# A change to a kernel

A Trainium2 kernel in raw Bass. Each change is traced through the code before it is run; then its result is given, and at the end why.

## The inputs

From the reference program:

~~~python
D_MODEL = 1024
BATCH = 1
SEQ = 512
DEPTH = 2
HEAD_DIM = 64
A_HEADS = 6
A_PAIRS = ((128, 1), (512, 4), (2048, 16))
B_HEADS = 4
B_QK_DIM = 32
B_V_DIM = 2 * B_QK_DIM
C_HEADS = 6
C_Q_LORA = 256
C_KV_LORA = 128
C_NOPE = 64
C_ROPE = 32
C_V = 64
ROPE_THETA = 10000.0
MIX_WIDTH = (A_HEADS + B_HEADS + C_HEADS) * HEAD_DIM
A_COLS = 3 * A_HEADS * HEAD_DIM
B_COLS = B_HEADS * (2 * 2 * B_QK_DIM + B_V_DIM)
C_COLS = C_Q_LORA + C_KV_LORA + C_ROPE
IN_COLS = A_COLS + B_COLS + C_COLS
NUM_BUCKETS = 32
MAX_DISTANCE = 2048
BIAS_HEADS = A_HEADS + B_HEADS
FF_DIM = -(-8 * D_MODEL // (3 * 256)) * 256
Q_BLOCK = 128
DEEPNORM_ALPHA = (2 * DEPTH) ** 0.25
DEEPNORM_BETA = (8 * DEPTH) ** -0.25
LN_EPS = 1e-5
LATENT_EPS = 1e-6
SUBLN_EPS = 1e-5
DEPTH_2 = 1
GRID_W = 64
CTX_LEN = 256
RET_HEADS = 4
RET_QK_DIM = 256
RET_V_DIM = 512
RET_CHUNK = 128
CONV_DIM = D_MODEL
CONV_WIDTH = 31
D_FF = 2816
ROPE_BASE = 10000.0
EPS = 1e-6
N_MOD = 9
RET_QK_W = RET_HEADS * RET_QK_DIM
def setup_inputs(seed=0):
    out = dict(first_inputs(seed))
    for name, value in second_inputs(seed + 1).items():
        if name != "x":
            out[name + "_2"] = value
    return out
def setup_inputs(seed=0):
    import zlib
    import numpy as np
    out = dict(_drawn_inputs(seed))
    spreads = {}
    factors = {'q_norm_g': 6.09, 'kv_norm_g': 3.589}
    for name, (base, spread) in spreads.items():
        noise = np.random.default_rng([zlib.crc32(name.encode()), seed]).standard_normal(out[name].shape)
        drawn = base * np.exp(spread * noise) if base else spread * noise
        out[name] = __import__('jax').numpy.asarray(drawn.astype(out[name].dtype))
    for name, factor in factors.items():
        out[name] = (out[name] * factor).astype(out[name].dtype)
    return out
~~~

## The kernel

This version passes the check below. Parts that the changes do not touch are left out, as marked.

~~~python
import math
from contextlib import ExitStack
import numpy as np
import concourse.bass as bass
from concourse import mybir
F32 = mybir.dt.float32
F32R = mybir.dt.float32r
ALU = mybir.AluOpType
ACT = mybir.ActivationFunctionType
ADD, SUB, MUL, MAX, MIN = ALU.add, ALU.subtract, ALU.mult, ALU.max, ALU.min
D = 1024
S = 512
SC = 256
DEPTH = 2
FF = 2816
ALPHA = (2 * DEPTH) ** 0.25
HIDDEN = [range(0, 6), range(6, 12), range(12, 17), range(17, 22)]
# ... lines 18 to 24 stand in the diff
VOFF = {}
NVEC = 0
for _name, _n in VECS:
    VOFF[_name] = NVEC
    NVEC += _n
def cols(first, n):
    return [range(first + 128 * i, first + 128 * i + 128) for i in range(n)]
def weight_plan():
# ... lines 33 to 49 stand in the diff
        t = cols(0, 6)
        for i in range(3):
            panel(("qkA", i), "w_in", l, range(8), t[2 * i:2 * i + 2])
# ... lines 53 to 69 left out
        vn = []
        for h in range(0, 6, 2):
            vn.append(list(range(128 * h + 64, 128 * h + 128)) + list(range(128 * h + 192, 128 * h + 256)))
# ... lines 73 to 81 stand in the diff
        for i in range(2):
            panel(("v", h, i), "w_in_2", 0, range(4 * i, 4 * i + 4), cols(2048 + 512 * h, 4))
        panel(("cv", 2 * h), "w_in_2", 0, range(8), [cols(6144 + 256 * h, 1)[0], cols(7168 + 256 * h, 1)[0]])
# ... lines 85 to 91 left out
    for f in range(0, 8, 2):
        panel(("gb", f), "w_in_2", 0, range(8), cols(9216 + 128 * f, 2))
    for f in range(0, 8, 2):
# ... lines 95 to 101 stand in the diff
        assert p["blocks"] <= 16
        p["at"] = at
        at += p["blocks"] * 128 * 128
    return plan, at
def lay_weights(inputs):
    plan, size = weight_plan()
    out = np.zeros(size, np.float32)
    for p in plan:
        srcs = p["src"] if isinstance(p["src"], tuple) else (p["src"],) * len(p["tiles"])
        view = out[p["at"]:p["at"] + p["blocks"] * 16384].reshape(128, len(p["ks"]), len(p["tiles"]), 128)
        k0, nk = p["ks"][0], len(p["ks"])
        for t, (src, cs) in enumerate(zip(srcs, p["tiles"])):
            w = inputs[src][p["layer"]][128 * k0:128 * (k0 + nk)]
            pad = sum(c < 0 for c in cs)
            if isinstance(cs, range):
                part = w[:, cs[0]:cs[-1] + 1]
            else:
                part = w[:, np.asarray(cs[pad:])]
# ... lines 120 to 158 left out
class Lane:
    def __init__(self, sem):
        self.sem, self.n, self.ops, self.seen = sem, 0, [], {}
    def wait(self, tokens):
        for t in tokens:
            if t is None or t == ():
                continue
            if isinstance(t, list):
                self.wait(t)
            elif self.seen.get(id(t[0]), 0) < t[1]:
                self.seen[id(t[0])] = t[1]
                self.ops.append(("wait", t[0], t[1]))
    def run(self, op, w, signal=True):
        self.wait(w)
# ... lines 173 to 176 left out
        self.ops.append(("op", op, self.sem, 1))
        return (self.sem, self.n)
    def last(self):
        return (self.sem, self.n)
    def replay(self, eng):
        for o in self.ops:
            if o[0] == "wait":
# ... lines 184 to 188 left out
class Slot:
    def __init__(self, ap):
        self.ap, self.tokens, self.taken = ap, [], False
    @property
    def free(self):
        return self.tokens
    @free.setter
    def free(self, tokens):
        self.tokens, self.taken = tokens, False
class Ring:
    def __init__(self, slots):
        self.slots, self.i = [x if isinstance(x, Slot) else Slot(x) for x in slots], 0
    def next(self):
        for _ in self.slots:
            s = self.slots[self.i % len(self.slots)]
            self.i += 1
            if not s.taken:
                break
        assert not s.taken
        s.taken = True
        return s
def build(nc, a, out, stop=None):
    plan, _ = weight_plan()
# ... lines 212 to 214 left out
    with ctx:
        def sb(name, shape, kb, dt=F32):
            return nc.alloc_sbuf_tensor_at(name, shape, dt, offset=base + int(kb * KB))
        def sem(name):
            return ctx.enter_context(nc.semaphore(name))
        PE, AC, VE, GP, SP = (Lane(sem("s_" + n)) for n in ("pe", "act", "dve", "pool", "sp"))
        banks = [ctx.enter_context(nc.psum_tensor(f"ps{i}", [128, 512], F32)) for i in range(8)]
        PB = Ring([b[:, :] for b in banks[:4]])
        OB = Ring([b[:, :] for b in banks[4:]])
        AB = Ring(PB.slots + OB.slots[:2])
        ZB = Ring(OB.slots[2:])
        def act(o, i, func, w, scale=1.0, bias=0.0, accum=None):
            if accum is None:
                return AC.run(lambda e: e.activation(o, i, func, bias=bias, scale=scale), w)
            return AC.run(lambda e: e.activation(o, i, func, bias=bias, scale=scale, accum_out=accum), w)
        def copy(L, o, i, w):
            if L is AC:
                return act(o, i, ACT.Copy, w)
            return L.run(lambda e: e.tensor_copy(o, i), w)
        def tt(o, x, y, op, w, L=VE):
            return L.run(lambda e: e.tensor_tensor(o, x, y, op), w)
        def ts(o, x, s1, op0, w, s2=None, op1=None, L=VE):
            if op1 is None:
                return L.run(lambda e: e.tensor_scalar(o, x, s1, None, op0), w)
            return L.run(lambda e: e.tensor_scalar(o, x, s1, s2, op0, op1), w)
        def stt(o, x, s, y, op0, op1, w):
            return VE.run(lambda e: e.scalar_tensor_tensor(out=o, in0=x, scalar=s, in1=y, op0=op0, op1=op1), w)
        def recip(o, i, w):
            return VE.run(lambda e: e.reciprocal(o, i), w)
        def mm(o, l, r, start, stop, w=(), signal=False):
            return PE.run(lambda e: e.matmul(o, l, r, start=start, stop=stop), w, signal)
        def mm3(o, l, r, start, stop, w=(), signal=False):
            mm(o, l[0], r[0], start, False, w)
            mm(o, l[0], r[1], False, False)
            return mm(o, l[1], r[0], False, stop, signal=signal)
        def dma(L, o, i, w, s, n):
            L.wait(w)
            L.ops.append(("op", lambda e: e.dma_start(o, i), s, 16))
            return (s, 16 * n)
        def raw(ap):
            return ap.bitcast(F32)
        def split(o, i, w):
            t = copy(AC, o[0], i, w)
            return tt(o[1], i, raw(o[0]), SUB, [t, w])
# ... lines 259 to 264 left out
        X = sb("X", [128, 8, 512], 48)
        A1 = (sb("A1h", [128, 8, 512], 64, F32R), sb("A1l", [128, 8, 512], 80, F32R))
        mats = sb("mats", [128, 512], 96)
        ident, flip, ones, half = (mats[:, 128 * i:128 * i + 128] for i in range(4))
        vec = sb("vec", [128, NVEC], 98)
        small = sb("small", [128, 416], 100)
        R = 101.75
        def v(name, i=0, n=1):
            return vec[:, VOFF[name] + i:VOFF[name] + i + n]
        sm_at = [0]
        def sm(n=1):
            sm_at[0] += n
            assert sm_at[0] <= 416
            return small[:, sm_at[0] - n:sm_at[0]]
        s_ld = [sem(f"s_ld{i}") for i in range(12)]
        s_w = [sem(f"s_w{i}") for i in range(2)]
# ... lines 281 to 285 left out
        stream = [p for p in plan if not p["raw"]]
        mods = [p for p in plan if p["raw"]]
        made = []
        def w_panel(q, buf, slot, s, n):
            w = q["blocks"] * 128
            src = bass.AP(wd.tensor, q["at"], [[w, 128], [1, w]])
            p = Panel()
            p.load = dma(SP, buf[:, 0:w], src, slot.free, s, n)
            p.n, p.nt, p.key, p.raw, p.buf = w, len(q["tiles"]), q["key"], q["raw"], buf
            return p
# ... lines 296 to 310 left out
        at = [0]
        def w_take(key):
            i = at[0]
            at[0] += 1
            assert stream[i]["key"] == key, (stream[i]["key"], key)
            w_prep(i)
            w_prep(i + 1)
            return made[i]
        def w_block(p, k, t, n=1):
            o = (k * p.nt + t) * 128
            if p.raw:
                return p.buf[:, o:o + 128 * n]
            return whi[p.i % 2][:, o:o + 128 * n], wlo[p.i % 2][:, o:o + 128 * n]
        def w_done(p, tok):
            hl[p.i % 2].free = [tok]
            w_load(p.i + 2)
        class Op:
            def __init__(self, pair, n):
                self.pair, self.n, self.tok = pair, n, [None] * 32
                self.read = []
            def at(self, k, lo=0, hi=None):
                hi = self.n if hi is None else hi
                return self.pair[0][:, k, lo:hi], self.pair[1][:, k, lo:hi]
        def product(bank, p, t, op, k0=0, w=(), cs=None):
            nk = p.n // 128 // p.nt
            o = bank.ap[:, 0:op.n] if cs is None else bank.ap[:, cs:cs + op.n]
            tok = None
            for k in range(nk):
                tok = mm3(o, w_block(p, k, t), op.at(k0 + k), k == 0, k == nk - 1,
                          [p.ready, bank.free, op.tok[k0 + k], w] if k == 0 else [op.tok[k0 + k]], k == nk - 1)
            return tok
        def product2(p, op, tiles=(0, 1), order=None):
            order = list(range(p.n // 128 // p.nt)) if order is None else order
            bs = [PB.next() for _ in tiles]
            toks = [None, None]
            for n, k in enumerate(order):
                for i, t in enumerate(tiles):
                    b, last = bs[i], n == len(order) - 1
                    toks[i] = mm3(b.ap[:, 0:op.n], w_block(p, k, t), op.at(k), n == 0, last,
                                  [p.ready, b.free if n == 0 else None, op.tok[k]], last)
            return bs, toks
        def tokens(p, accs, op, k0, k1, cstart):
            tok = None
            for k in range(k0, k1):
                for st, b in enumerate(accs):
                    n = 128 * p.nt
# ... lines 357 to 363 stand in the diff
            return dma(GP, o, i, [], s_ld[nld[0] - 1], 1)
        w_load(0)
        s_x = [sem(f"s_x{i}") for i in range(4)]
# ... lines 367 to 370 left out
        T0 = R + 22
# ... lines 372 to 375 left out
        t_mats = ld(mats[:, :], a["mats"])
        t_vec = ld(vec[:, :], a["vec"])
# ... lines 378 to 383 left out
        eps5, eps6, warm = sm(), sm(), sm()
# ... lines 385 to 388 left out
        for l in range(DEPTH):
# ... lines 390 to 395 left out
            t_nlam.append(ts(nl, df, -LAM_INIT[l], ADD, [t]))
            nlam.append(nl)
            t_sbl.append(ts(sg, v("subln", l), 1.0 - LAM_INIT[l], MUL, [t_vec]))
# ... lines 399 to 410 stand in the diff
        hk = sb("hk", [128, 10, 512], T0 + 18)
        for i in range(2):
            b = PB.next()
# ... lines 414 to 416 left out
        s_g = sem("s_g")
# ... lines 418 to 420 left out
        t_tb = [None] * 10 + [t_caus]
# ... lines 422 to 428 left out
        TMP = None
        RS = None
        def scratch(kb, name):
            nonlocal TMP, RS
            T = sb("tmp_" + name, [128, 4, 512], kb)
            TMP = Ring([T[:, i, :] for i in range(3)])
            RS = Slot(T[:, 3, :])
            hand_over()
            for s in TMP.slots + [RS]:
                s.free = [fence]
        fence = []
        def hand_over():
# ... lines 441 to 456 stand in the diff
                for _ in range(n):
                    c, s_, tok, q = self.wait.pop(0)
                    self.t = mm(self.b.ap[:, 0:self.n], ones, s_, c == 0, c == self.nch - 1,
                                [self.b.free if c == 0 else None, tok, t_mats], True)
# ... lines 461 to 466 stand in the diff
            b = (bank or PB).next()
            t = None
            for i, s in enumerate(srcs):
# ... lines 470 to 472 left out
        def square_sum(srcs, toks, n, lhs=None, bank=None):
# ... lines 474 to 481 left out
            return b, t
        def rstd(b, t, n, count, eps):
            act(warm, eps5, ACT.Sqrt, [t_e5])
# ... lines 485 to 515 stand in the diff
                ta = stt(q.ap[:, 0:n], src[:, c, 0:n], sc(c), RS.ap[:, 0:n], MUL, MUL, [t, t_sc, q.free])
                if sh is None:
                    op.tok[c] = split(op.at(c), q.ap[:, 0:n], [ta, w])
                else:
# ... lines 520 to 613 stand in the diff
                    for op, hid, add in streams:
                        bs, tb_ = product2(p, hid)
                        for i in range(2):
# ... lines 617 to 631 left out
        VC = sb("VC", [128, 4, 384], 64)
        LQ = (sb("LQh", [128, 2, 512], T0 + 30, F32R), sb("LQl", [128, 2, 512], T0 + 34, F32R))
        LK = (sb("LKh", [128, 1, 512], T0 + 38, F32R), sb("LKl", [128, 1, 512], T0 + 40, F32R))
        KR = sb("KR", [128, 512], T0 + 42)
        PP = sb("PP", [128, 4, 512], T0 + 44)
        PT = sb("PT", [128, 2, 13, 128], T0 + 52)
        HA = sb("HA", [128, 3, 512], T0 + 65)
        LR = HA[:, 1:3, :]
        HID = (sb("HIDh", [128, 6, 512], T0, F32R), sb("HIDl", [128, 6, 512], T0 + 12, F32R))
# ... lines 641 to 646 stand in the diff
            opA1.tok[c] = split(opA1.at(c), X[:, c, :], [x_tok[c]])
        evac_flip = [0]
        def copy_out(o, i, w):
# ... lines 650 to 653 left out
        for l in range(DEPTH):
# ... lines 655 to 666 left out
            for n in range(3):
                p = w_take(("qkA", n))
                bs, tb_ = product2(p, opA1)
# ... lines 670 to 684 left out
            def scores(qk, i):
                qap, kap, toks = qk
# ... lines 687 to 869 left out
            t_qc, t_kc, t_vc = [None] * 6, [None] * 6, [None] * 4
            def kcol(h):
                return KC[h // 3][:, h % 3, :]
            def third_kind():
                p = w_take(("uq",))
                sc = 96 ** -0.5
                for h in range(6):
# ... lines 877 to 881 left out
                    tv = stt(q2.ap[64:96, :], b.ap[64:96, :], -sc, rope[64:96, 0, :], MUL, MUL, [t, ta, q2.free])
# ... lines 883 to 898 left out
                for s4 in range(4):
# ... lines 900 to 902 left out
                    t_vc[s4] = copy_out(VC[:, s4, :], b.ap[:, 0:384], [t, over])
                    b.free = [t_vc[s4]]
                    yield
# ... lines 906 to 918 stand in the diff
                for i in range(2):
                    b, t = bs[i], tb_[i]
                    xt_[f + i] = stt(X[:, f + i, :], X[:, f + i, :], ALPHA, b.ap, MUL, ADD, [t, x_tok[f + i]])
                    b.free = [xt_[f + i]]
                    total.push(f + i, xt_[f + i])
# ... lines 924 to 934 stand in the diff
                    op.tok[c] = split_plus(op.at(c), q.ap, v("ln", g0 + 8 + c), [ta, read])
                    q.free = [op.tok[c]]
# ... lines 937 to 943 stand in the diff
            sil = Ring([SIL[:, i, :] for i in range(2)])
            for s_ in sil.slots:
                s_.free = [fence]
            acc_tok = list(h_tok)
            def add_first(f, b, t, g):
                if g == 0:
                    acc_tok[f] = stt(X[:, f, :], X[:, f, :], ALPHA, b.ap, MUL, ADD, [t, acc_tok[f], opN.tok[f]])
# ... lines 951 to 983 stand in the diff
            t = tt(la, la, dec, MAX, [t])
            t = act(la, la, ACT.Exp, [t], scale=-1.0)
            t = ts(lb, la, 2.0, ADD, [t])
# ... lines 987 to 993 left out
            t = tt(lc, lc, la, MUL, [t])
            tmn = ts(ld_, dec, 0.0, MIN, [t_vec])
            t = stt(lg, lc, -2.0, ld_, MUL, ADD, [t, tmn])
# ... lines 997 to 1019 stand in the diff
                xa[f] = stt(X[:, f, :], b.ap, gain[:, f:f + 1], X[:, f, :], MUL, ADD, [t, xa[f], tg])
                return xa[f]
# ... lines 1022 to 1035 stand in the diff
            for s_ in TMP.slots + [RS]:
                s_.free = [fence, t_spill]
            O_ = sb("O_", [128, 4, 512], 48)
            DT = sb("DT", [128, 896], R)
            DC = sb("DC", [128, 640], R + 3.5)
            YR = sb("YR", [128, 8, 512], R + 24)
# ... lines 1042 to 1052 left out
            XT = sb("XT", [128, 896], R + 100.25)
            RP = sb("RP", [128, 144], R + 103.75)
            s_c2 = sem("s_c2")
# ... lines 1056 to 1066 left out
            s_cv = [sem(f"s_cv{i}") for i in range(2)]
            t_cv = [None] * 8
# ... lines 1069 to 1120 left out
            for h in range(HEADS):
# ... lines 1122 to 1219 left out
                for c in range(4):
# ... lines 1221 to 1224 left out
                    tv = tt(q.ap, q.ap, O_[:, c, :], MUL, [ta, t_o[c]])
# ... lines 1226 to 1257 left out
            SGB = sb("SGB", [128, 8, 512], R + 40)
            CV = sb("CV", [128, 8, 512], R + 56)
            YO = (sb("YOh", [128, 8, 512], R + 72, F32R), sb("YOl", [128, 8, 512], R + 88, F32R))
            scratch(R, "d")
            for s_ in TMP.slots + [RS]:
                s_.free = [fence]
            s_cr = sem("s_cr")
            t_cvr = dma(GP, CV[:, :, :], a["scv"], [t_cv, fence], s_cr, 1)
# ... lines 1266 to 1287 stand in the diff
                for i in range(2):
                    b, t = bs[i], tb_[i]
                    c = f + i
# ... lines 1291 to 1316 stand in the diff
            s_out = sem("s_out")
            t_fin = [dma(SP, out[:, c, :], X[:, c, :], [x_tok[c]], s_out, c + 1) for c in range(8)][-1]
        SP.wait([t_fin])
        block = ctx.enter_context(nc.Block())
        @block.sync
        def _(eng):
            SP.replay(eng)
        @block.gpsimd
        def _(eng):
            GP.replay(eng)
        @block.scalar
        def _(eng):
            AC.replay(eng)
        @block.tensor
        def _(eng):
            PE.replay(eng)
        @block.vector
        def _(eng):
# ... lines 1335 to 1340 left out
    def put(name, cols_, at=0):
# ... lines 1342 to 1349 left out
    for name, src, n in (("nf1", "norm_ffn1_2", 8), ("nmix", "norm_mix_2", 8), ("nf2", "norm_ffn2_2", 8),
                         ("gn", "ret_gn_w_2", 16), ("convb", "conv_b_2", 8), ("clnw", "conv_ln_w_2", 8),
                         ("clnb", "conv_ln_b_2", 8)):
# ... lines 1353 to 1365 left out
def kernel(**inputs):
# ... lines 1367 to 1373 left out
    aps["scv"] = nc.dram_tensor("scv", (128, 8, 512), F32).ap()
# ... lines 1375 to 1379 left out
~~~

## The check

Each version is built for the chip and then run in the instruction-level simulator with its race detector on. The run must end, and the outputs must be finite and agree with the reference within bounds. A version can fail by a data race, a semaphore race, a deadlock, NaN or inf, wrong values, a read of memory that it has not written, or a refusal by the build. The simulator fills memory that was never written with NaN and refuses most reads of bytes that still belong to an earlier tile.

## Change 1, to the kernel above

~~~diff
--- before.py
+++ after.py
@@ -18,7 +18,8 @@
 CONV_W = 31
 HEADS = 4
 NEG = 1e30
-FILL_A, FILL_B = 1.6, 0.9
+FILL_A, FILL_B, FILL_C = 1.6, 0.9, 1.8
+MODS_C, MODS_0 = 48, 16
 LAM_INIT = [0.8 - 0.6 * math.exp(-0.3 * l) for l in range(DEPTH)]
 VECS = [("bmod", 72), ("ln", 64), ("qg", 4), ("kvg", 2), ("subln", 2), ("nf1", 8), ("nmix", 8), ("nf2", 8),
         ("fin", 8), ("gn", 16), ("convw", 8 * CONV_W), ("convb", 8), ("clnw", 8), ("clnb", 8), ("decay", 8)]
@@ -33,17 +34,12 @@
     plan = []
     def panel(key, src, layer, ks, tiles, raw=False):
         plan.append({"key": key, "src": src, "layer": layer, "ks": list(ks), "tiles": tiles, "raw": raw})
-    mod = [0]
-    def mod_panel():
-        if mod[0] < 36:
-            panel(("mod", mod[0]), "w_mod_2", 0, range(8), cols(256 * mod[0], 2), raw=True)
-            mod[0] += 1
-    def ffn(name, gate, up, down, layer, gcol, ucol, mods):
+    for m in range(36):
+        panel(("mod", m), "w_mod_2", 0, range(8), cols(256 * m, 2), raw=True)
+    def ffn(name, gate, up, down, layer, gcol, ucol):
         for g, js in enumerate(HIDDEN):
             for j in js:
                 panel((name, "gu", j), (gate, up), layer, range(8), [cols(gcol + 128 * j, 1)[0], cols(ucol + 128 * j, 1)[0]])
-                if mods:
-                    mod_panel()
             for f in range(0, 8, 2):
                 panel((name, "down", g, f), down, layer, js, cols(128 * f, 2))
     for l in range(DEPTH):
@@ -73,9 +69,8 @@
         panel(("ukv",), "w_ukv", l, range(1), kn + vn)
         for f in range(0, 8, 2):
             panel(("wo", f), "w_o", l, range(8), cols(128 * f, 2))
-        ffn(("ffn", l), "w_gate", "w_up", "w_down", l, 0, 0, True)
-    assert mod[0] == 36
-    ffn(("ffn1",), "w_ffn1_in_2", "w_ffn1_in_2", "w_ffn1_out_2", 0, 0, FF, False)
+        ffn(("ffn", l), "w_gate", "w_up", "w_down", l, 0, 0)
+    ffn(("ffn1",), "w_ffn1_in_2", "w_ffn1_in_2", "w_ffn1_out_2", 0, 0, FF)
     for h in range(HEADS):
         panel(("q", h), "w_in_2", 0, range(8), cols(256 * h, 2))
         panel(("k", h), "w_in_2", 0, range(8), cols(1024 + 256 * h, 2))
@@ -95,7 +90,7 @@
         panel(("co", f), "w_conv_out_2", 0, range(8), cols(128 * f, 2))
     for f in range(0, 8, 2):
         panel(("wout", f), "w_out_2", 0, range(8), cols(128 * f, 2))
-    ffn(("ffn2",), "w_ffn2_in_2", "w_ffn2_in_2", "w_ffn2_out_2", 0, 0, FF, False)
+    ffn(("ffn2",), "w_ffn2_in_2", "w_ffn2_in_2", "w_ffn2_out_2", 0, 0, FF)
     at = 0
     for p in plan:
         p["blocks"] = len(p["ks"]) * len(p["tiles"])
@@ -357,7 +352,6 @@
                     tok = mm3(b.ap[:, 0:n], op.at(k, 128 * st, 128 * st + 128), w_block(p, k - k0, 0, p.nt),
                               k == 0, k == 7, [p.ready, b.free if k == 0 else None, op.tok[k]], k == k1 - 1)
             return tok
-        bg = []
         nld = [0]
         def ld(o, i):
             nld[0] += 1
@@ -399,12 +393,7 @@
             sbl.append(sg)
         csil = sm(16)
         t_csil = act(csil, cc, ACT.Silu, [t_cc])
-        cs4 = sb("cs4", [128, 8, 4], 100 + 1.625, F32R)
         csv = csil.rearrange("p (k n) -> p k n", n=2)
-        t_ = copy(VE, cs4[:, :, 0:2], csv, [t_csil])
-        t_cs4 = tt(cs4[:, :, 2:4], csv, raw(cs4[:, :, 0:2]), SUB, [t_])
-        sum4 = sm(2)
-        t_sum4 = tt(sum4[0:4, :], ident[0:4, 0:2], ident[0:4, 2:4], ADD, [t_mats])
         MOD = sm(144)
         t_mod = [None] * 36
         grow = sb("grow", [10, 640], T0 + 49)
@@ -441,16 +430,33 @@
             nonlocal fence
             fence = [PE.last(), AC.last(), VE.last(), GP.last()]
         class Stat:
-            def __init__(self, n, nch, square, src, ring=None, lag=2):
-                self.lag = lag
-                self.n, self.nch, self.square, self.src, self.wait, self.b = n, nch, square, src, [], (ring or OB).next()
+            def __init__(self, n, nch, square, src, ring=None, lag=2, acc=None):
+                self.lag, self.acc = lag, acc
+                self.n, self.nch, self.square, self.src, self.wait = n, nch, square, src, []
+                self.b = None if acc else (ring or OB).next()
+                self.ta = None
             def push(self, c, tok):
+                n = self.n
+                if self.acc:
+                    o = self.acc.ap[:, 0:n]
+                    if self.square and c == 0:
+                        self.ta = act(o, self.src(c), ACT.Square, [tok, self.acc.free])
+                    elif self.square:
+                        q = TMP.next()
+                        t = act(q.ap[:, 0:n], self.src(c), ACT.Square, [tok, q.free])
+                        self.ta = tt(o, o, q.ap[:, 0:n], ADD, [self.ta, t], L=GP)
+                        q.free = [self.ta]
+                    elif c == 0:
+                        self.ta = tok
+                    else:
+                        self.ta = tt(o, self.src(0) if c == 1 else o, self.src(c), ADD, [self.ta, tok, self.acc.free], L=GP)
+                    return
                 if len(self.wait) >= self.lag:
                     self.flush(1)
                 if self.square:
                     q = TMP.next()
-                    ta = act(q.ap[:, 0:self.n], self.src(c), ACT.Square, [tok, q.free])
-                    self.wait.append((c, q.ap[:, 0:self.n], ta, q))
+                    ta = act(q.ap[:, 0:n], self.src(c), ACT.Square, [tok, q.free])
+                    self.wait.append((c, q.ap[:, 0:n], ta, q))
                 else:
                     self.wait.append((c, self.src(c), tok, None))
             def flush(self, n):
@@ -461,6 +467,11 @@
                     if q is not None:
                         q.free = [self.t]
             def done(self):
+                if self.acc:
+                    self.b = OB.next()
+                    self.t = mm(self.b.ap[:, 0:self.n], ones, self.acc.ap[:, 0:self.n], True, True,
+                                [self.b.free, self.ta, t_mats], True)
+                    self.acc.free = [self.t]
                 self.flush(len(self.wait))
                 return self.b, self.t
         def col_sum(srcs, toks, n, lhs=None, bank=None):
@@ -485,31 +496,37 @@
             t = act(RS.ap[:, 0:n], b.ap[:, 0:n], ACT.Sqrt, [t, RS.free, t_e5, t_e6], scale=1.0 / count, bias=eps)
             b.free = [t]
             return recip(RS.ap[:, 0:n], RS.ap[:, 0:n], [t])
-        def layer_norm(src, nch, n, toks, eps, emit, total=None):
+        def layer_norm(src, nch, n, toks, eps, emit, total=None, gap=None):
             cnt = 128 * nch
             if total is None:
                 total = Stat(n, nch, False, lambda c: src[:, c, 0:n])
                 for c in range(nch):
                     total.push(c, toks[c])
             b, t = total.done()
+            if gap:
+                gap(2)
             sq = Stat(n, nch, True, lambda c: src[:, c, 0:n])
             for c in range(nch):
                 tc = stt(src[:, c, 0:n], b.ap[:, 0:n], -1.0 / cnt, src[:, c, 0:n], MUL, ADD, [t, toks[c]])
                 sq.push(c, tc)
             b.free = [tc]
             b, t = sq.done()
+            if gap:
+                gap(4)
             t = rstd(b, t, n, cnt, eps)
             last = None
             for c in range(nch):
                 last = emit(c, t)
             RS.free = [VE.last()]
             return last
-        def rms_mod(src, op, nch, n, toks, eps, sc, sh, w=(), t_sc=None, total=None):
+        def rms_mod(src, op, nch, n, toks, eps, sc, sh, w=(), t_sc=None, total=None, gap=None):
             if total is None:
                 total = Stat(n, nch, True, lambda c: src[:, c, 0:n])
                 for c in range(nch):
                     total.push(c, toks[c])
             b, t = total.done()
+            if gap:
+                gap(5)
             t = rstd(b, t, n, 128 * nch, eps)
             for c in range(nch):
                 q = TMP.next()
@@ -520,94 +537,102 @@
                     op.tok[c] = split_plus(op.at(c), q.ap[:, 0:n], sh(c), [ta, w])
                 q.free = [op.tok[c]]
             RS.free = [VE.last()]
-        mod_at, mod_made = [0], []
+        mod_made = []
         s_md = [sem(f"s_md{i}") for i in range(2)]
-        mraw, mhl = [Slot(None), Slot(None)], Slot(None)
+        mraw = [Slot(None), Slot(None)]
         MW = [sb(f"MW{i}", [128, 2048], T0 + 28 + 8 * i) for i in range(2)]
-        MH = (sb("MWh", [128, 2048], T0 + 44, F32R), sb("MWl", [128, 2048], T0 + 52, F32R))
-        def mod_load(limit):
+        mrow = Ring([sb(f"mrow{i}", [2, 256], T0 + 69 + i)[:, :] for i in range(2)])
+        mod_limit, mod_n, mod_wait = [0], [0], []
+        def mod_load():
             m = len(mod_made)
-            if m < limit:
-                p = w_panel(mods[m], MW[m % 2], mraw[m % 2], s_md[m % 2], m // 2 + 1)
-                mod_made.append(p)
-        def mod_prep(m, limit):
-            if m < limit:
-                h = copy(AC, MH[0][:, :], MW[m % 2][:, :], [mod_made[m].load, mhl.free])
-                t = tt(MH[1][:, :], MW[m % 2][:, :], raw(MH[0][:, :]), SUB, [h, mod_made[m].load, mhl.free])
-                mod_made[m].ready = t
-                mraw[m % 2].free = [t]
-                mod_load(limit)
-        def mod_begin(limit):
-            mraw[0].free, mraw[1].free, mhl.free = [fence], [fence], [fence]
-            for r in mrow.slots:
-                r.free = [fence]
-            mod_load(limit)
-            mod_load(limit)
-            mod_prep(mod_at[0], limit)
-        def mod_step(limit):
-            m = mod_at[0]
-            if m >= limit:
-                return
-            p = mod_made[m]
-            b = PB.next()
-            t = None
-            for k in range(8):
-                for part in MH:
-                    t = mm(b.ap[0:4, 0:256], cs4[:, k, :], part[:, 256 * k:256 * k + 256],
-                           k == 0 and part is MH[0], k == 7 and part is MH[1], [p.ready, b.free, t_cs4], k == 7)
-            mhl.free = [t]
-            mod_at[0] += 1
-            r = mrow.next()
-            r.free = [copy(AC, r.ap, b.ap[0:4, 0:256], [t, r.free])]
-            b.free = r.free
-            mod_prep(m + 1, limit)
-            mod_turn()
-            mod_wait.append((m, r, r.free))
-            if mod_at[0] == limit:
-                mod_turn()
-        mrow = Ring([sb(f"mrow{i}", [4, 256], T0 + 60 + i)[:, :] for i in range(2)])
-        mod_wait = []
+            if m < mod_limit[0]:
+                mod_made.append(w_panel(mods[m], MW[m % 2], mraw[m % 2], s_md[m % 2], m // 2 + 1))
+        def mod_begin(limit, guard):
+            mod_limit[0] = limit
+            for s_ in mraw + mrow.slots:
+                s_.free = [guard]
+            mod_load()
+            mod_load()
         def mod_turn():
             if not mod_wait:
                 return
             m, r, tr = mod_wait.pop(0)
-            b = PB.next()
+            b = AB.next()
             for tl in range(2):
-                t = mm(b.ap[:, 2 * tl:2 * tl + 2], r.ap[:, 128 * tl:128 * tl + 128], sum4[0:4, :], True, True,
-                       [tr, b.free, t_sum4], tl == 1)
+                t = mm(b.ap[:, 2 * tl:2 * tl + 2], r.ap[:, 128 * tl:128 * tl + 128], ident[0:2, 0:2], True, True,
+                       [tr, b.free, t_mats], tl == 1)
             r.free = [t]
             for tl in range(2):
                 d = MOD[:, 4 * m + 2 * tl:4 * m + 2 * tl + 2]
                 t_mod[m] = ts(d, b.ap[:, 2 * tl:2 * tl + 2], v("bmod", 2 * m + tl), ADD, [t, t_vec])
             b.free = [t_mod[m]]
+        def mod_parts():
+            for m in range(36):
+                p = mod_made[m]
+                b = AB.next()
+                for k in range(8):
+                    t = mm(b.ap[0:2, 0:256], csv[:, k, :], p.buf[:, 256 * k:256 * k + 256], k == 0, k == 7,
+                           [p.load, b.free, t_csil], k == 7)
+                    if k % 2 and k < 7:
+                        yield
+                mraw[m % 2].free = [t]
+                mod_turn()
+                r = mrow.next()
+                tr = copy(VE, r.ap, b.ap[0:2, 0:256], [t, r.free])
+                b.free = [tr]
+                mod_wait.append((m, r, tr))
+                mod_n[0] = m + 1
+                mod_load()
+                yield
+        mod_gen = mod_parts()
+        def mod_fill(n=4 * 36):
+            for _ in range(n):
+                if mod_n[0] >= mod_limit[0]:
+                    break
+                next(mod_gen)
+            if mod_n[0] >= mod_limit[0]:
+                mod_turn()
+        def mod_filler(n):
+            for _ in range(n):
+                mod_fill(1)
+                yield
         def mod(i, c, who):
             k = 2 * (8 * i + c) + who
             return MOD[:, k:k + 1]
-        def ffn(name, streams, silu_tmp, limit=0, last=None):
+        def gated(p, stream, jj, silu_tmp):
+            op, hid, add = stream
+            n = op.n
+            if n == 512:
+                (bg_, bu), (t1, t2) = product2(p, op)
+                gate, up = bg_.ap, bu.ap
+            else:
+                bg_ = bu = PB.next()
+                for i in range(2):
+                    for k in range(8):
+                        t1 = mm3(bg_.ap[:, 256 * i:256 * i + n], w_block(p, k, i), op.at(k), k == 0, k == 7,
+                                 [p.ready, bg_.free, op.tok[k]], k == 7)
+                        if k % 2:
+                            yield
+                t2 = t1
+                gate, up = bg_.ap[:, 0:n], bg_.ap[:, 256:256 + n]
+            q = silu_tmp.next()
+            ta = act(q.ap[:, 0:n], gate, ACT.Silu, [t1, q.free])
+            tv = tt(q.ap[:, 0:n], q.ap[:, 0:n], up, MUL, [ta, t2])
+            bg_.free, bu.free = [tv], [tv]
+            hid.tok[jj] = split(hid.at(jj), q.ap[:, 0:n], [tv, hid.read])
+            q.free = [hid.tok[jj]]
+            yield
+        def ffn(name, streams, silu_tmp, last=None, early=(), between=None):
             for g, js in enumerate(HIDDEN):
+                if g == 2 and between:
+                    between()
                 for jj, j in enumerate(js):
-                    p = w_take((name, "gu", j))
-                    tail = None
-                    for op, hid, add in streams:
-                        n = op.n
-                        if n == 512:
-                            (bg_, bu), (t1, t2) = product2(p, op)
-                            gate, up = bg_.ap, bu.ap
-                        else:
-                            bg_ = bu = PB.next()
-                            t1 = product(bg_, p, 0, op, cs=0)
-                            t2 = product(bg_, p, 1, op, cs=256, w=[t1])
-                            t1 = t2
-                            gate, up = bg_.ap[:, 0:n], bg_.ap[:, 256:256 + n]
-                        tail = t2
-                        q = silu_tmp.next()
-                        ta = act(q.ap[:, 0:n], gate, ACT.Silu, [t1, q.free])
-                        tv = tt(q.ap[:, 0:n], q.ap[:, 0:n], up, MUL, [ta, t2])
-                        bg_.free, bu.free = [tv], [tv]
-                        hid.tok[jj] = split(hid.at(jj), q.ap[:, 0:n], [tv, hid.read])
-                        q.free = [hid.tok[jj]]
-                    w_done(p, tail)
-                    mod_step(limit)
+                    done = j < len(early)
+                    p = early[j] if done else w_take((name, "gu", j))
+                    for stream in streams[:1] if done else streams:
+                        for _ in gated(p, stream, jj, silu_tmp):
+                            pass
+                    w_done(p, PE.last())
                 for f in range(0, 8, 2):
                     p = w_take((name, "down", g, f))
                     t = None
@@ -641,6 +666,35 @@
         SIL = sb("SIL", [128, 2, 512], T0 + 24)
         scratch(T0 + 71, "a")
         nm, le, rl = sm(24), sm(24), sm(24)
+        HC = sb("HC", [128, 8, 256], R)
+        HIDC = (sb("HIDCh", [128, 6, 256], R + 8, F32R), sb("HIDCl", [128, 6, 256], R + 14, F32R))
+        HIDM = (sb("HIDMh", [128, 6, 512], R + 24, F32R), sb("HIDMl", [128, 6, 512], R + 36, F32R))
+        UC1 = (sb("UC1h", [128, 8, 256], R + 66, F32R), sb("UC1l", [128, 8, 256], R + 74, F32R))
+        SIL2 = sb("SIL2", [128, 2, 512], R + 82)
+        opC, hidm, hidc = Op(UC1, 256), Op(HIDM, 512), Op(HIDC, 256)
+        s_hc = sem("s_hc")
+        MODv = MOD.rearrange("p (i c w) -> p i c w", c=8, w=2)
+        m1, m1c, m2, m2c, m3, g1, g1c, g3 = (sm(8) for _ in range(8))
+        def t_m(i):
+            return t_mod[4 * i:4 * i + 4]
+        def scaled(o, name, i, who):
+            return stt(o, MODv[:, i, :, who], 1.0, v(name, 0, 8), ADD, MUL, [t_m(i), t_vec])
+        def halved(o, i, who):
+            return ts(o, MODv[:, i, :, who], 0.5, MUL, [t_m(i)])
+        def col(ap):
+            return lambda c: ap[:, c:c + 1]
+        def context():
+            rms_mod(HC, opC, 8, 256, [t_hc] * 8, eps6, col(m1c), lambda c: mod(0, c, 1), w=[fence], t_sc=[t1b, t_m(0)])
+        def early_context():
+            for jj in range(2):
+                early.append(w_take((("ffn1",), "gu", jj)))
+                yield from gated(early[jj], (opC, hidc, None), jj, sil)
+        def gap(n):
+            for i in range(n):
+                if i % 3 == 2:
+                    mod_fill(1)
+                else:
+                    next(fill, None)
         opA1 = Op(A1, 512)
         x_tok = list(t_x)
         for c in range(8):
@@ -906,13 +960,14 @@
                 w_done(p, t)
             attend([[(mrows(QB, h, m), mrows(KB_, h, m), [t_qb[h // 2], t_kb[h // 2]]) for m in range(2)] for h in range(4)],
                    VB, t_vb, lambda h: (6 + h, t_tb[6 + h]), sub_norm, third_kind(), FILL_B)
+            mod_begin((MODS_0, 36)[l], [PE.last(), AC.last(), VE.last(), GP.last()])
             attend([[(QC[:, h, :], kcol(h), [t_qc[h], t_kc[h]])] for h in range(6)],
-                   VC, t_vc, lambda h: (10, t_tb[10]), to_heads)
+                   VC, t_vc, lambda h: (10, t_tb[10]), to_heads, mod_filler(MODS_C), FILL_C)
             t = PE.last()
             for c in range(3):
                 opH.tok[c] = split(opH.at(c), HA[:, c, :], [ha_tok[c], t])
             xt_ = [None] * 8
-            total = Stat(512, 8, False, lambda c: X[:, c, :])
+            total = Stat(512, 8, False, lambda c: X[:, c, :], acc=RS)
             for f in range(0, 8, 2):
                 p = w_take(("wo", f))
                 bs, tb_ = product2(p, opH, order=[3, 4, 5, 6, 7, 0, 1, 2])
@@ -924,11 +979,12 @@
                 w_done(p, t)
             t_heads_read = t
             opN = Op(A1, 512)
-            def ln_emit(g0, op, toks, read):
+            def ln_emit(g0, op, toks, read, push=None):
                 def emit(c, t):
                     if op is None:
                         ta = stt(X[:, c, :], X[:, c, :], v("ln", g0 + c), RS.ap, MUL, MUL, [t, t_vec])
-                        toks[c] = ts(X[:, c, :], X[:, c, :], v("ln", g0 + 8 + c), ADD, [ta])
+                        toks[c] = act(X[:, c, :], X[:, c, :], ACT.Identity, [ta, t_vec], bias=v("ln", g0 + 8 + c))
+                        push(c, toks[c])
                         return
                     q = TMP.next()
                     ta = stt(q.ap, X[:, c, :], v("ln", g0 + c), RS.ap, MUL, MUL, [t, t_vec, q.free])
@@ -937,7 +993,7 @@
                     toks[c] = tt(X[:, c, :], raw(op.at(c)[0]), raw(op.at(c)[1]), ADD, [op.tok[c]], L=GP)
                 return emit
             h_tok = [None] * 8
-            layer_norm(X, 8, 512, xt_, eps5, ln_emit(32 * l, opN, h_tok, [t_heads_read]), total)
+            layer_norm(X, 8, 512, xt_, eps5, ln_emit(32 * l, opN, h_tok, [t_heads_read]), total, mod_fill)
             hand_over()
             hid = Op(HID, 512)
             hid.read = [fence]
@@ -951,33 +1007,29 @@
                 else:
                     acc_tok[f] = tt(X[:, f, :], X[:, f, :], b.ap, ADD, [t, acc_tok[f]])
                 return acc_tok[f]
-            limit = (22, 36)[l]
-            mod_begin(limit)
-            total = Stat(512, 8, False, lambda c: X[:, c, :])
-            ffn(("ffn", l), [(opN, hid, add_first)], sil, limit, {512: total.push})
+            total = Stat(512, 8, False, lambda c: X[:, c, :], acc=RS)
+            if l + 1 == DEPTH:
+                t_hc = dma(GP, HC[:, :, :], a["ctxT"], [fence], s_hc, 1)
+                t1b, t1a = scaled(m1c, "nf1", 1, 1), scaled(m1, "nf1", 1, 0)
+            ffn(("ffn", l), [(opN, hid, add_first)], sil, {512: total.push}, between=context if l + 1 == DEPTH else None)
             x_tok = [None] * 8
             if l + 1 < DEPTH:
                 opA1 = Op(A1, 512)
-                layer_norm(X, 8, 512, acc_tok, eps5, ln_emit(32 * l + 16, opA1, x_tok, [PE.last()]), total)
+                layer_norm(X, 8, 512, acc_tok, eps5, ln_emit(32 * l + 16, opA1, x_tok, [PE.last()]), total, mod_fill)
+                mod_fill()
             else:
-                layer_norm(X, 8, 512, acc_tok, eps5, ln_emit(32 * l + 16, None, x_tok, None), total)
+                sil = Ring([SIL2[:, i, :] for i in range(2)])
+                for s_ in sil.slots:
+                    s_.free = [fence]
+                hidc.read = [fence]
+                early = []
+                fill = early_context()
+                tot_x = Stat(512, 8, True, lambda c: X[:, c, :], lag=2)
+                layer_norm(X, 8, 512, acc_tok, eps5, ln_emit(32 * l + 16, None, x_tok, None, tot_x.push), total, gap)
         if stop == 1:
             s_out = sem("s_out")
             t_fin = dma(SP, out, X[:, :, :], [x_tok], s_out, 1)
         else:
-            MODv = MOD.rearrange("p (i c w) -> p i c w", c=8, w=2)
-            t_m = list(t_mod)
-            def scaled(name, i, who):
-                o = sm(8)
-                return o, stt(o, MODv[:, i, :, who], 1.0, v(name, 0, 8), ADD, MUL, [t_m, t_vec])
-            def halved(i, who):
-                o = sm(8)
-                return o, ts(o, MODv[:, i, :, who], 0.5, MUL, [t_m])
-            def col(ap):
-                return lambda c: ap[:, c:c + 1]
-            (m1, t1a), (m1c, t1b), (m2, t2a), (m2c, t2b), (m3, t3a) = (
-                scaled("nf1", 1, 0), scaled("nf1", 1, 1), scaled("nmix", 4, 0), scaled("nmix", 4, 1), scaled("nf2", 7, 0))
-            (g1, t1c), (g1c, t1d), (g3, t3b) = halved(2, 0), halved(2, 1), halved(8, 0)
             dec = v("decay", 0, 8)
             la, lb, lc, ld_, lg, nlg, b256, b512 = (sm(8) for _ in range(8))
             t = ts(la, dec, -1.0, MUL, [t_vec])
@@ -997,23 +1049,16 @@
             t = ts(nlg, lg, -1.0, MUL, [t])
             ts(b256, lg, 256.0, MUL, [t])
             t_lg = ts(b512, lg, 512.0, MUL, [t])
-            scratch(R + 92, "b")
-            HC = sb("HC", [128, 8, 256], R)
-            UC = (sb("UCh", [128, 8, 256], R + 8, F32R), sb("UCl", [128, 8, 256], R + 16, F32R))
-            HIDM = (sb("HIDMh", [128, 6, 512], R + 24, F32R), sb("HIDMl", [128, 6, 512], R + 36, F32R))
-            HIDC = (sb("HIDCh", [128, 6, 256], R + 48, F32R), sb("HIDCl", [128, 6, 256], R + 54, F32R))
-            SIL2 = sb("SIL2", [128, 2, 512], R + 60)
-            s_hc = sem("s_hc")
-            t_hc = dma(GP, HC[:, :, :], a["ctxT"], [fence], s_hc, 1)
             opX = Op(A1, 512)
-            opC = Op(UC, 256)
-            rms_mod(X, opX, 8, 512, x_tok, eps6, col(m1), lambda c: mod(0, c, 0), w=[PE.last()], t_sc=[t1a, t_m])
-            rms_mod(HC, opC, 8, 256, [t_hc] * 8, eps6, col(m1c), lambda c: mod(0, c, 1), w=[fence], t_sc=[t1b, t_m])
-            hidm, hidc = Op(HIDM, 512), Op(HIDC, 256)
-            hidm.read, hidc.read = [fence], [fence]
-            sil = Ring([SIL2[:, i, :] for i in range(2)])
-            for s_ in sil.slots:
-                s_.free = [fence]
+            rms_mod(X, opX, 8, 512, x_tok, eps6, col(m1), lambda c: mod(0, c, 0), w=[PE.last()], t_sc=[t1a, t_m(0)],
+                    total=tot_x, gap=gap)
+            mod_fill()
+            for _ in fill:
+                pass
+            hand_over()
+            t1c, t1d, t3b = halved(g1, 2, 0), halved(g1c, 2, 1), halved(g3, 8, 0)
+            t2a, t2b, t3a = scaled(m2, "nmix", 4, 0), scaled(m2c, "nmix", 4, 1), scaled(m3, "nf2", 7, 0)
+            hidm.read = [fence]
             xa = list(x_tok)
             ca = [t_hc] * 8
             def add_x(f, b, t, g, gain, tg):
@@ -1022,14 +1067,15 @@
             def add_c(f, b, t, g):
                 ca[f] = stt(HC[:, f, :], b.ap[:, 0:256], g1c[:, f:f + 1], HC[:, f, :], MUL, ADD, [t, ca[f], t1d])
                 return ca[f]
-            tot_x = Stat(512, 8, True, lambda c: X[:, c, :], lag=1)
+            tot_x = Stat(512, 8, True, lambda c: X[:, c, :], acc=RS)
             tot_c = Stat(256, 8, True, lambda c: HC[:, c, :], lag=1)
-            ffn(("ffn1",), [(opX, hidm, lambda f, b, t, g: add_x(f, b, t, g, g1, t1c)), (opC, hidc, add_c)], sil, 0,
-                {512: tot_x.push, 256: tot_c.push})
+            ffn(("ffn1",), [(opX, hidm, lambda f, b, t, g: add_x(f, b, t, g, g1, t1c)), (opC, hidc, add_c)], sil,
+                {512: tot_x.push, 256: tot_c.push}, early)
             read1 = PE.last()
+            UC = (sb("UCh", [128, 8, 256], R + 8, F32R), sb("UCl", [128, 8, 256], R + 16, F32R))
             opU, opUC = Op(A1, 512), Op(UC, 256)
-            rms_mod(X, opU, 8, 512, xa, eps6, col(m2), lambda c: mod(3, c, 0), w=[read1], t_sc=[t2a, t_m], total=tot_x)
-            rms_mod(HC, opUC, 8, 256, ca, eps6, col(m2c), lambda c: mod(3, c, 1), w=[read1], t_sc=[t2b, t_m], total=tot_c)
+            rms_mod(X, opU, 8, 512, xa, eps6, col(m2), lambda c: mod(3, c, 0), w=[read1], t_sc=[t2a, t_m(3)], total=tot_x)
+            rms_mod(HC, opUC, 8, 256, ca, eps6, col(m2c), lambda c: mod(3, c, 1), w=[read1], t_sc=[t2b, t_m(3)], total=tot_c)
             s_sx = sem("s_sx")
             t_spill = dma(GP, a["sx"], X[:, :, :], [xa], s_sx, 1)
             scratch(56, "c")
@@ -1266,22 +1312,31 @@
             s_xr = sem("s_xr")
             t_xr = dma(GP, X[:, :, :], a["sx"], [t_spill, fence], s_xr, 1)
             t_sg = [None] * 8
-            for f in range(0, 8, 2):
-                p = w_take(("gb", f))
-                for i in range(2):
-                    b = PB.next()
-                    t = product(b, p, i, opU)
-                    t_sg[f + i] = act(SGB[:, f + i, :], b.ap, ACT.Sigmoid, [t, fence, t_cv])
-                    b.free = [t_sg[f + i]]
-                w_done(p, t)
-            t_u = t
-            opCv = Op(A1, 512)
+            gb_at = [0]
+            def gate_b(n=2):
+                f = gb_at[0]
+                if f < 8:
+                    gb_at[0] += 2
+                    p = w_take(("gb", f))
+                    bs, tb_ = product2(p, opU)
+                    for i in range(2):
+                        b, t = bs[i], tb_[i]
+                        t_sg[f + i] = act(SGB[:, f + i, :], b.ap, ACT.Sigmoid, [t, fence, t_cv])
+                        b.free = [t_sg[f + i]]
+                    w_done(p, t)
+            opCv = Op(YO, 512)
             def conv_norm(c, t):
                 ta = stt(CV[:, c, :], CV[:, c, :], v("clnw", c), RS.ap, MUL, MUL, [t, t_vec])
                 ta = act(CV[:, c, :], CV[:, c, :], ACT.Silu, [ta, t_vec], bias=v("clnb", c))
-                opCv.tok[c] = split(opCv.at(c), CV[:, c, :], [ta, t_u])
-            layer_norm(CV, 8, 512, [t_cvr] * 8, eps6, conv_norm)
-            opY = Op(YO, 512)
+                opCv.tok[c] = split(opCv.at(c), CV[:, c, :], [ta, fence])
+            gate_b()
+            total = Stat(512, 8, False, lambda c: CV[:, c, :], acc=RS)
+            for c in range(8):
+                total.push(c, t_cvr)
+            gate_b()
+            layer_norm(CV, 8, 512, [t_cvr] * 8, eps6, conv_norm, total, gate_b)
+            t_u = PE.last()
+            opY = Op(A1, 512)
             for f in range(0, 8, 2):
                 p = w_take(("co", f))
                 bs, tb_ = product2(p, opCv)
@@ -1291,26 +1346,28 @@
                     tv = tt(SGB[:, c, :], SGB[:, c, :], b.ap, MUL, [t, t_sg[c]])
                     b.free = [tv]
                     tv = tt(YR[:, c, :], YR[:, c, :], SGB[:, c, :], ADD, [tv, yr_tok[c]])
-                    opY.tok[c] = split(opY.at(c), YR[:, c, :], [tv, fence])
+                    opY.tok[c] = split(opY.at(c), YR[:, c, :], [tv, t_u])
                 w_done(p, t)
             xa = [t_xr] * 8
+            tot_x = Stat(512, 8, True, lambda c: X[:, c, :], acc=RS)
             for f in range(0, 8, 2):
                 p = w_take(("wout", f))
                 bs, tb_ = product2(p, opY)
                 for i in range(2):
                     b, t = bs[i], tb_[i]
-                    xa[f + i] = stt(X[:, f + i, :], b.ap, mod(5, f + i, 0), X[:, f + i, :], MUL, ADD, [t, t_xr, t_m])
+                    xa[f + i] = stt(X[:, f + i, :], b.ap, mod(5, f + i, 0), X[:, f + i, :], MUL, ADD, [t, t_xr, t_m(5)])
                     b.free = [xa[f + i]]
+                    tot_x.push(f + i, xa[f + i])
                 w_done(p, t)
-            scratch(R + 92, "e")
+            hand_over()
             opX = Op(A1, 512)
-            rms_mod(X, opX, 8, 512, xa, eps6, col(m3), lambda c: mod(6, c, 0), w=[PE.last()], t_sc=[t3a, t_m])
-            hidm = Op(HIDM, 512)
+            rms_mod(X, opX, 8, 512, xa, eps6, col(m3), lambda c: mod(6, c, 0), w=[PE.last()], t_sc=[t3a, t_m(6)], total=tot_x)
             hidm.read = [fence]
+            sil = Ring([SIL2[:, i, :] for i in range(2)])
             for s_ in sil.slots:
                 s_.free = [fence]
-            total = Stat(512, 8, True, lambda c: X[:, c, :])
-            ffn(("ffn2",), [(opX, hidm, lambda f, b, t, g: add_x(f, b, t, g, g3, t3b))], sil, 0, {512: total.push})
+            total = Stat(512, 8, True, lambda c: X[:, c, :], acc=RS)
+            ffn(("ffn2",), [(opX, hidm, lambda f, b, t, g: add_x(f, b, t, g, g3, t3b))], sil, {512: total.push})
             b, t = total.done()
             t = rstd(b, t, 512, 1024, eps6)
             x_tok = [stt(X[:, c, :], X[:, c, :], v("fin", c), RS.ap, MUL, MUL, [t, t_vec]) for c in range(8)]
~~~

### Trace

1. Hunks in order.
 - Constants: `FILL_C`, `MODS_C = 48` and `MODS_0 = 16` are new.
 - `weight_plan`: the 36 raw mod panels come first in the plan, and `ffn` loses `mods`.
 - `cs4` and `sum4` go; `csv` becomes the stationary operand.
 - `Stat` gains `acc`, a running sum in the RS slot made on the Pool engine.
 - `layer_norm` and `rms_mod` gain `gap`.
 - Mod code: `MW` stays at T0+28 and T0+36, `MWh`/`MWl` go, `mrow` becomes `[2, 256]` and moves from T0+60+i to T0+69+i, and a generator `mod_parts` replaces `mod_step`.
 - `ffn` gains `early` and `between`, with the gated part in `gated`.
 - New early allocations: HC, HIDC, HIDM, UC1, SIL2, and the scale vectors.
 - Layer loop: `mod_begin` now stands before the third `attend`, which gets `mod_filler(MODS_C)`.
 - The RS accumulator, `context`, `early_context` and `tot_x` are added around the layer tails.
 - Last phase: `opCv` and `opY` swap between YO and A1, and `gate_b` is spread over the norm.

2. `Stat` with `acc=RS`. Could the accumulator collide with `rstd`, which writes `RS.ap`? `done` multiplies `ones` by the accumulator and sets `self.acc.free = [self.t]`; `rstd` waits on `RS.free`. For the non-square case, c=0 only keeps the token, c=1 writes `o = src(0) + src(1)` after `self.acc.free`, and c=7 adds the last chunk. All operands are SBUF, so the Pool engine may read them. `context()` uses RS at g=2, while `total.push` runs only in the last group's down product. This closes.

3. Mod product. `csv[:, k, :]` is 128×2 and `p.buf[:, 256k:256k+256]` is 128×256, so the output is 2×256 in one bank, accumulated over k=0..7 with start at k=0. Each panel yields after k=1, 3 and 5 and once at its end: four steps. `MODS_C = 48` is therefore at most 12 panels, below the layer-0 limit of 16. The turn multiplies the two-partition row by `ident[0:2, 0:2]`, giving 128×2. The shapes agree.

4. Where do MW's bytes lie during the third `attend`? MW covers T0+28..T0+44. LQ is T0+30..38, LK T0+38..42, KR T0+42..44. These belong to the latent projections, run as `third_kind()` in the second `attend`. The guard `[PE.last(), AC.last(), VE.last(), GP.last()]` is taken after that call and becomes `mraw` free, which `w_panel` gives the load as its wait. Whether that generator is drained by then is in lines left out. On the printed lines the old readers precede the loads.

5. And `mrow`? `[2, 256]` in fp32 is 1024 bytes per partition, so slot 0 is T0+69..70 and slot 1 is T0+70..71, on partitions 0 and 1. PT at T0+52 holds 2·13·128·4 = 13312 bytes, 13 KiB, and ends at T0+65. HA is `sb("HA", [128, 3, 512], T0 + 65)`, 6 KiB, T0+65..71. `HA[:, 2, :]` is exactly T0+69..71. The two mrow slots together cover all 512 columns of `HA[0:2, 2, :]`.

6. Is HA dead while mod rows are written? After the third `attend` stands `opH.tok[c] = split(opH.at(c), HA[:, c, :], [ha_tok[c], t])` for c in 0..2, so `HA[:, 2, :]` is read after it. What it holds: the output product visits chunks in the order 3..7, 0, 1, 2, and chunks 0..2 are the six heads of the first kind in the mixed width. VC at 64 covers 64..70, the bytes of `A1h[:, 0:3]`, in use through the third `attend`, which explains parking those heads in HA and waiting for `t = PE.last()`. The writer is in lines left out, but chunk 2 holds live head data at the split either way.

7. By hand, layer 0. `mod_begin(16, guard)` runs first; the guard puts the row writes after earlier work. Panel 0's fourth step copies its row with `copy(VE, r.ap, b.ap[0:2, 0:256], ...)` into mrow0, over `HA[0:2, 2, 0:256]`. Panel 1 fills mrow1, over `HA[0:2, 2, 256:512]`. A middle panel, 6, reuses mrow0; panel 11 would be the last of 48 steps. How many steps the filler really takes depends on `attend`, left out, but two panels suffice. Then the split reads chunk 2, whose partitions 0 and 1 hold raw modulation rows instead of two features of a head. In layer 1 panels 16 onward do the same.

8. Does a wait close it? The row copy waits on `[t, r.free]`, with `r.free` the guard or the previous turn. Neither names the split, which comes later in program order, so no wait can put the split first. Had the chunk been written during the third `attend` instead, nothing printed would order that write against mrow, and the pending row would be destroyed.

9. Would it appear as a race instead? A row copy is on VectorE and is later awaited by the TensorE turn of the next panel; the split waits on `PE.last()`. The last row has no turn yet, but later head work on VectorE probably reaches ScalarE before the split. The overwrite is thus mostly ordered, and the outcome is finite values in the wrong place. A race on the last row is possible, its lines being left out.

10. Size. Both features are wrong for all 512 queries in both layers. Two features of 1024 replaced by unrelated values of comparable size move the `w_o` product by a few percent, while the three-term split products indicate tight bounds.

11. Remaining places. `early_context` takes two panels of `ffn1` without `w_done`; `w_take` of the second calls `w_prep(i + 1)`, a third panel on a two-slot ring whose first is still needed. The body of `w_prep` is left out, so no finding. HC at R, HIDC at R+8..20, UC1 at R+66..82 and SIL2 at R+82..86 miss MW (R+50..66), mrow (R+91..93) and TMP (R+93). `opCv` in YO and `opY` in A1 wait on `fence` and on `t_u = PE.last()` after `opU`'s last reads; this closes.

12. Forecast: the mod rows overwrite two partitions of the parked head chunk before its split, on every schedule once two panels are filled. Wrong finite values are expected first, with a data race as the lesser alternative.

Verdict before the run: it gives wrong values (chance of passing: 14 in 100).

### Result

The version failed with a data race.

~~~text
RaceCondition: Single-core race (core 0)
READ(HA_91) without proper synchronization with prior op WRITE(mrow1_73) which is DVE instruction #489, but this READ is only synchronized with DVE instructions through #486.
Prior Instruction I-19549 : DVE TensorCopy out=[dt.float32@mrow1_73_set:[[256, 2], [1, 256]]] in=[dt.float32@ps3_set:[[512, 2], [1, 256]]]  update:S[s_dve]++1
Current Instruction I-1393 : ACT Activation wait:S[s_act]>=92 out=[dt.float32r@A1h_56_set+1024:[[4096, 128], [1, 512]]] in=[dt.float32@HA_91_set+1024:[[1536, 128], [1, 512]], 0, 1, 0] func=ActivationFunctionType.Copy  update:S[s_act]++1
~~~

## Trying a fix

Steps 5 to 9 found it: `mrow1_73`, written by DVE #489, covers `HA_91`, whose third chunk (+1024) ACT still splits, synchronized only through DVE #486. Moving `mrow` set it off. Rows need bytes dead during attention; each spent `MW` panel supplies them, without guessing at unprinted space.

~~~diff
--- before.py
+++ after.py
@@ -542,5 +542,4 @@
         mraw = [Slot(None), Slot(None)]
         MW = [sb(f"MW{i}", [128, 2048], T0 + 28 + 8 * i) for i in range(2)]
-        mrow = Ring([sb(f"mrow{i}", [2, 256], T0 + 69 + i)[:, :] for i in range(2)])
         mod_limit, mod_n, mod_wait = [0], [0], []
         def mod_load():
@@ -550,5 +549,5 @@
         def mod_begin(limit, guard):
             mod_limit[0] = limit
-            for s_ in mraw + mrow.slots:
+            for s_ in mraw:
                 s_.free = [guard]
             mod_load()
@@ -560,7 +559,8 @@
             b = AB.next()
             for tl in range(2):
-                t = mm(b.ap[:, 2 * tl:2 * tl + 2], r.ap[:, 128 * tl:128 * tl + 128], ident[0:2, 0:2], True, True,
+                t = mm(b.ap[:, 2 * tl:2 * tl + 2], r[:, 128 * tl:128 * tl + 128], ident[0:2, 0:2], True, True,
                        [tr, b.free, t_mats], tl == 1)
-            r.free = [t]
+            mraw[m % 2].free = [t]
+            mod_load()
             for tl in range(2):
                 d = MOD[:, 4 * m + 2 * tl:4 * m + 2 * tl + 2]
@@ -570,4 +570,5 @@
             for m in range(36):
                 p = mod_made[m]
+                mod_turn()
                 b = AB.next()
                 for k in range(8):
@@ -576,12 +577,9 @@
                     if k % 2 and k < 7:
                         yield
-                mraw[m % 2].free = [t]
-                mod_turn()
-                r = mrow.next()
-                tr = copy(VE, r.ap, b.ap[0:2, 0:256], [t, r.free])
+                r = p.buf[0:2, 0:256]
+                tr = copy(VE, r, b.ap[0:2, 0:256], [t])
                 b.free = [tr]
                 mod_wait.append((m, r, tr))
                 mod_n[0] = m + 1
-                mod_load()
                 yield
         mod_gen = mod_parts()
~~~

The row copy waits for its panel's last matmul, the turn waits for that copy, and the buffer's next load waits for the turn; the rows now lie in `MW`, so no row touches `HA`. Turning at the start of the next panel issues each load before its panel is needed and adds no live bank. No space is added. The unprinted `w_prep` behind `early_context`, and later phases that this run never reached, remain the main risks. Chance of passing: 66 in 100.

The patched version passed the check.

The pass bears out that keeping rows out of `HA` cures the fault; nothing was run on a chip. A buffer's reload now waits for its row's turn, giving up the reload straight after the panel's products. "Moving `mrow` set it off" is incomplete: `mod_begin` also moved ahead of the third `attend`, and the old rows at T0+60 lay in `PT`. The earlier turn was not tested alone. That the bytes of `MW` are dead during the third `attend` rests on the left-out lines that step 4 names; the pass supports it.

## Why change 1 failed

A read must be synchronized with the prior write of the same bytes; the message supplies this rule. Before the change, each layer's `mod_begin` ran only after that layer's split and freed the rows with a `fence` holding `AC.last()`, and `mod_step` turned the last row at the limit, so no row was pending at a split; the rows at T0+60 also lay outside `HA`.

A chip would likely be harmed: the Trainium skill's architecture page calls unsynchronized concurrent access to the same memory a real hazard, and the copy also overwrites head data (values not run).

The trace in hindsight. Steps 5 and 6 found the shared bytes, and step 8 saw that no wait could put the split first. Step 9 rightly saw that the last row has no turn yet and allowed a race on it. It went wrong in assuming that "later head work on VectorE probably reaches ScalarE before the split"; the message shows that ScalarE had seen none of the VectorE work from the copy back to #487.

The printed lines show which row is exposed; whether other work in `attend` covers it is in lines left out, and the message settles that. The split names only `ha_tok[c]` and `PE.last()`. In the failing version the `mod_turn()` in `mod_parts` handles the previous panel's row, so the newest copy stays in `mod_wait`. The closing turn in `mod_fill` needs `mod_n[0] >= mod_limit[0]`; step 3's own bound of 12 panels, against a limit of 16, excludes that in layer 0. The next turn can come only in the `layer_norm` gap, after the split. If all 12 panels ran, the pending one is panel 11, in the slot the message names.

Step 12 then ranked wrong values above the race. Overwritten values remain likely but were not run; the detector stopped first. Step 11's open question on `early_context` concerns lines that the patched version keeps, and that version passed.

To carry over. When a change moves a background job, or its buffers, under a phase whose buffers are still live, compare its fixed addresses with those buffers and, for any overlap, list the exact tokens that the later reader waits on, including for the job's last, still pending item. Where the overlapped data is still needed, a wait that puts the overwrite before the read would remove only the race; the bytes must be kept apart, or written after the last read.
